# A change to a kernel

A Trainium2 kernel in raw Bass. Each change is traced through the code before it is run; then its result is given, and at the end why.

## The inputs

From the reference program:

~~~python
D_MODEL = 1024
BATCH = 1
SEQ = 256
DEPTH = 2
N_A_LAYERS = max(1, DEPTH // 2)
N_B_LAYERS = DEPTH - N_A_LAYERS
RMS_EPS = 1e-6
NEG_INF = -1e30
MLSTM_HEADS = 4
MLSTM_V_DIM = D_MODEL // MLSTM_HEADS
MLSTM_QK_DIM = MLSTM_V_DIM // 2
MLSTM_CHUNK = 64
GATE_SOFTCAP = 15.0
NSA_HEADS = 16
NSA_HEAD_DIM = D_MODEL // NSA_HEADS
NSA_KV_GROUPS = 4
NSA_GROUP_SIZE = NSA_HEADS // NSA_KV_GROUPS
CMP_BLOCK = 32
CMP_STRIDE = 16
SEL_BLOCK = 64
SEL_TOPK = 16
WINDOW = 512
Q_BLOCK = 128
FORCED_SCORE = 1e6
ROPE_THETA = 500000.0
ROPE_DIM = NSA_HEAD_DIM // 4
MOE_GROUPS = 4
MOE_EXPERTS_PER_GROUP = 8
MOE_EXPERTS = MOE_GROUPS * MOE_EXPERTS_PER_GROUP
MOE_TOPK = 2
MOE_HIDDEN = D_MODEL // 4
kernel_name = 'yoco_mlstm_nsa_hier_moe'
~~~

The reference program's inputs, by name, type and shape:

~~~text
x: float32 [1, 256, 1024]
mlstm_norm: float32 [1, 1024]
mlstm_w_in: float32 [1, 1024, 3080]
mlstm_gate_bias: float32 [1, 8]
mlstm_head_norm: float32 [1, 1024]
mlstm_w_out: float32 [1, 1024, 1024]
kv_norm: float32 [1024]
kv_w: float32 [1024, 1536]
cmp_pe_k: float32 [32, 64]
cmp_w1_k: float32 [2048, 64]
cmp_w2_k: float32 [64, 64]
cmp_pe_v: float32 [32, 64]
cmp_w1_v: float32 [2048, 64]
cmp_w2_v: float32 [64, 64]
nsa_norm: float32 [1, 1024]
nsa_w_q: float32 [1, 1024, 1072]
nsa_w_out: float32 [1, 1024, 1024]
moe_norm: float32 [2, 1024]
moe_w_group: float32 [2, 1024, 4]
moe_b_group: float32 [2, 4]
moe_w_router: float32 [2, 1024, 32]
moe_b_router: float32 [2, 32]
moe_w_gate: float32 [2, 32, 1024, 256]
moe_w_up: float32 [2, 32, 1024, 256]
moe_w_down: float32 [2, 32, 256, 1024]
final_norm: float32 [1024]
~~~

## The kernel

This version passes the check below. Parts that the changes do not touch are left out, as marked.

~~~python
from contextlib import ExitStack
import numpy as np
import concourse.bass as bass
from concourse import mybir
P = 128
D = 1024
S = 256
T = S // P
KT = D // P
EPS = 1e-6
NEG = -1e30
MH, MDK, MDV = 4, 128, 256
SOFTCAP = 15.0
NGATE = 2 * MH
O_GATES = 2 * MH * MDK + 2 * MH * MDV
NH, DH, NG = 16, 64, 4
# ... lines 17 to 25 left out
NE = MG * ME
# ... lines 27 to 29 left out
SLOTS = 2 * S
# ... lines 31 to 34 left out
LC = 512
LOAD = KT * LC
RING = 6
L_A, L_AOUT = 0, 6
L_MOE = (8, 64)
L_KV0, L_CMP, L_KV1, L_Q, L_NOUT = 56, 57, 58, 60, 62
N_LOADS = 112
# ... lines 42 to 48 stand in the diff
    LANDED.append(_count[_n % RING])
def constants():
    f32 = np.float32
# ... lines 52 to 68 left out
        "before": row < col, "ones": np.ones((P, P)), "iota": np.tile(np.arange(SLOTS), (P, 1)),
# ... lines 70 to 75 left out
    at, place = 0, {}
    for name, a in parts.items():
        place[name] = (at, at + a.shape[1])
        at += a.shape[1]
    return np.ascontiguousarray(np.concatenate([np.asarray(a, f32) for a in parts.values()], 1)), place
def build(nc, x, mlstm_norm, mlstm_w_in, mlstm_gate_bias, mlstm_head_norm, mlstm_w_out, kv_norm, kv_w,
# ... lines 82 to 88 stand in the diff
    with ctx:
        def sb(name, shape, dt=fp32):
# ... lines 91 to 103 stand in the diff
            return const[:, place[name][0]:place[name][1]]
# ... lines 105 to 109 left out
        G_A, G_HEAD, G_KV, G_Q, G_MOE = 0, 1, 2, 3, 4
# ... lines 111 to 122 left out
        def cut(a, b, shape=None, parts=P):
            v = area[0:parts, a:b]
            if shape:
                v = v.rearrange(shape[0], **shape[1])
            return v
        qkT = cut(0, 2048, ("p (u t) -> p u t", {"t": S}))
        vA = cut(2048, 4096, ("p (t h v) -> p t h v", {"t": T, "h": MH}))
        og = cut(4096, 6144, ("p (t h v) -> p t h v", {"t": T, "h": MH}))
        EA = cut(6144, 6912, ("p (b n) -> p b n", {"b": 2}))
        PA = cut(6912, 7680, ("p (b n) -> p b n", {"b": 2}))
        gA = [cut(7680 + i * S, 7680 + (i + 1) * S, parts=MH) for i in range(8)]
# ... lines 134 to 141 left out
        KV = cut(0, 3072, ("p (t u n) -> p t u n", {"t": T, "u": 6}))
        QT = cut(3072, 7168, ("p (a r j t) -> p a r j t", {"a": 2, "r": 2, "j": HG}))
        KTn = cut(7168, 8192, ("p (b a t) -> p b a t", {"b": 2, "a": 2}))
        QN = cut(8192, 10240, ("p (t a j r d) -> p t a j r d", {"t": T, "a": 2, "j": HG, "r": 2}))
# ... lines 146 to 161 left out
        nmax = sb("nmax", [P, NBUF, 2])
# ... lines 163 to 169 stand in the diff
        hid = cut(8448, 8704)
        hidT = cut(8704, 8960, ("p (f n) -> p f n", {"f": FT}))
        g1, g2 = cut(8960, 9216), cut(9216, 9472)
        diag = cut(9472, 10496, ("p (t i n) -> p t i n", {"t": T, "i": 4}))
# ... lines 174 to 184 left out
        first = sb("first", [P, NE])
# ... lines 186 to 191 left out
        ex7 = [cut(11520 + 256 * i, 11520 + 256 * i + MAX_EXTRA * NE, ("p (x e) -> p x e", {"e": NE})) for i in range(3)]
        exr = [sb(f"exr{i}", [P, MAX_EXTRA]) for i in range(5)]
        gfin = cut(0, 1024)
# ... lines 195 to 200 stand in the diff
        gfin_in = sem("gfin_in")
        out_done = sem("out_done")
        h_ready = sem("h_ready")
        sq_ready = sem("sq_ready")
        ms_ready = sem("ms_ready")
        rstd_ready = sem("rstd_ready")
        xs_ready = sem("xs_ready")
        xt_done = sem("xt_done")
        xt_ready = sem("xt_ready")
        dve_step = sem("dve_step")
        act_step = sem("act_step")
        const_ready = sem("const_ready")
        dve_final = sem("dve_final")
        terms = sem("terms")
        neghalf_ready = sem("neghalf_ready")
        mgate_done, mgate_ready, mgateT_done, tanh_ready = map(sem, ("mgate_done", "mgate_ready", "mgateT_done", "tanh_ready"))
        logf_ready, am_ready, col_done, col_ready = map(sem, ("logf_ready", "am_ready", "col_done", "col_ready"))
        em_ready = sem("em_ready")
        projA_read = sem("projA_read")
        og_ready = sem("og_ready")
        eA_done, eA_ready, sA_done, pA_ready, numA_done = map(sem, ("eA_done", "eA_ready", "sA_done", "pA_ready", "numA_done"))
        ssA_ready, uA_ready, powA_ready, hsA_ready, hsT_done, hsT_ready = map(sem, (
            "ssA_ready", "uA_ready", "powA_ready", "hsA_ready", "hsT_done", "hsT_ready"))
        projN_read = sem("projN_read")
        ngate_done, ngate_exp, ngate_read = map(sem, ("ngate_done", "ngate_exp", "ngate_read"))
        cT_done, cT_ready, c1_ready, c1_exp, c1s_ready, c2_done, c2_ready, kcT_done, kcT_ready = map(sem, (
# ... lines 227 to 230 left out
        sN_done, mN_ready, eN_ready, pN_ready, ptN_done, ptN_v, ptN_a, oN_done, oN_read = map(sem, (
# ... lines 232 to 234 left out
        sel_ready, diag_ready, bcast_done, bcast_ready, table_ready = map(sem, (
            "sel_ready", "diag_ready", "bcast_done", "bcast_ready", "table_ready"))
        gather_done, gather_v, gather_a, pad_ready = map(sem, ("gather_done", "gather_v", "gather_a", "pad_ready"))
        win_ready, silu_ready, hid_ready, hT_done, hT_ready, y_v, y_a, gt_ready, comb_done = map(sem, (
            "win_ready", "silu_ready", "hid_ready", "hT_done", "hT_ready", "y_v", "y_a", "gt_ready", "comb_done"))
        extra = [{n: sem(f"x_{n}{layer}") for n in ("step", "table", "w", "win", "up", "silu", "hid", "hT_done",
# ... lines 241 to 245 left out
        def columns(n):
            return ring[:, n % RING, :].rearrange("p (k c) -> p k c", k=KT)
        def pair_up(n):
            return ring[:, n % RING, :].rearrange("p (r k f) -> p r k f", r=2, k=KT)
        def pair_down(n):
# ... lines 251 to 256 stand in the diff
            for t in range(T):
# ... lines 258 to 262 left out
            def load(n, src):
                if n >= RING:
                    sp.wait_ge(used, 2 * (n - RING + 1))
                sp.dma_start(columns(n), src).then_inc(load_in[n % RING], 16)
            def load_moe(layer):
                base = L_MOE[layer]
                def turn(i):
                    for j in range(TURN):
                        e = (i * TURN + j) * 2
                        for m, w in enumerate((moe_w_gate, moe_w_up, moe_w_down)):
                            n = base + 3 * j + m
                            sp.wait_ge(used, 2 * (n - RING + 1) + 2 * RING * i)
                            if m == 2:
                                src = w[layer, ds(e, 2)].rearrange("r (f p) d -> p r f d", p=P)
                                sp.dma_start(pair_down(n), src).then_inc(load_in[n % RING], 16)
                            else:
                                src = w[layer, ds(e, 2)].rearrange("r (p k) f -> p r (k f)", k=KT)
# ... lines 280 to 322 left out
        def _(pool):
# ... lines 324 to 333 left out
                               neghalf[:, :], ALU.pow).then_inc(powA_ready, 1)
# ... lines 335 to 345 stand in the diff
            rms(4)
        @block.scalar
        def _(act):
# ... lines 349 to 364 left out
            for dst, src in smalls:
                act.dma_start(dst, src).then_inc(small_in, 16)
            def squares(n):
                for t in range(T):
                    if n == 0:
                        act.wait_ge(x_in[t], 16)
                    else:
# ... lines 372 to 388 stand in the diff
            for hd in range(MH):
# ... lines 390 to 392 left out
                act.activation(EA[:, hd % 2, 0:S], bank[hd % 2][:, 0:S], ACT.Exp, bias=a_col[:, 0, hd:hd + 1]).then_inc(eA_ready, 1)
                act.activation(EA[:, hd % 2, S:S + P], bank[hd % 2][:, S:S + P], ACT.Exp, bias=a_col[:, 1, hd:hd + 1]).then_inc(eA_ready, 1)
            for hd in range(MH):
                for t in range(T):
# ... lines 397 to 404 stand in the diff
                act.activation(one[5][:, :], one[4][:, :], ACT.Exp).then_inc(route_exp2, 1)
                for k in range(1, KT, 2):
                    act.wait_ge(gather_done, KT * layer + k + 1)
                    act.activation(Xs[:, k, 0:SLOTS], bank[k % 4][:, :], ACT.Copy,
                                   scale=gains[:, G_MOE + layer, k:k + 1]).then_inc(gather_a, 1)
# ... lines 410 to 414 left out
                def window(i, j, first):
                    if not first:
                        act.wait_ge(used, base + 6 * (j - 2) + 4 + 6 * TURN * i)
                    for r in range(2):
                        start = act.value_load(table[0:1, ds((i * TURN + j) * 2 + r, 1)], min_val=0, max_val=SLOTS)
                        act.activation(xwin[:, j % 2, r, :, :], Xs[:, :, ds(start, WIN)], ACT.Copy).then_inc(win_ready, 1)
                def turn(i, first=False, last=False):
                    for j in range(TURN):
                        if not (last and j == TURN - 1):
                            window(i, j + 1, first and j + 1 < 2)
                        at = base + 6 * j + 6 * TURN * i
# ... lines 426 to 440 left out
                with act.If(n_top > WIN):
                    act.wait_ge(q["table"], 1)
                    act.wait_ge(comb_done, p0 + PAIRS)
                    def again(j):
                        start = act.value_load(table[0:1, ds(j + T_XFIRST, 1)], min_val=0, max_val=SLOTS)
                        act.activation(xwin[:, 0, 0, :, :], Xs[:, :, ds(start, WIN)], ACT.Copy).then_inc(q["win"], 1)
# ... lines 447 to 449 left out
                        act.activation(hidT[:, :, 0:WIN], bank[7][:, 0:FT * P].rearrange("p (f n) -> p f n", f=FT)[:, :, 0:WIN], ACT.Copy).then_inc(q["hT"], 1)
                    again(0)
                    with act.Fori(1, MAX_EXTRA) as j:
# ... lines 453 to 466 stand in the diff
                    dst, src = KTn[:, 1, :, :], bank[1][:, :]
                else:
                    dst, src = QT[DH:P, (i - 2) // 2, 1, 2 * (i % 2):2 * (i % 2) + 2, :], bank[i % 4][DH:P, :]
                act.activation(dst, src.rearrange("p (a t) -> p a t", a=2), ACT.Copy).then_inc(qkT_a, 1)
# ... lines 471 to 481 left out
            def evac(u):
# ... lines 483 to 486 left out
                act.activation(PTn[:, u % 4, 0:n], bank[2 + u % 2][:, 0:n], ACT.Copy).then_inc(ptN_a, 1)
            exps(0)
            exps(1)
            for u in range(T * NH):
# ... lines 491 to 496 stand in the diff
        def _(dve):
# ... lines 498 to 502 left out
            def scale_rows(n):
                dve.wait_ge(sq_ready, T * (n + 1))
                dve.tensor_scalar(ms[:, :], sq[:, :], 1.0 / D, EPS, ALU.mult, ALU.add).then_inc(ms_ready, 1)
                dve.wait_ge(rstd_ready, n + 1)
                if n < 4:
                    for t in range(T):
                        dve.tensor_scalar(xs[:, t, :, :], h[:, t, :].rearrange("p (q k) -> p k q", k=KT),
                                          rstd[:, t:t + 1], None, ALU.mult).then_inc(xs_ready, 1)
            def evac_xT(done, gain_of):
                for b in range(4):
                    dve.wait_ge(xt_done, done + b + 1)
                    for i, g in enumerate(gain_of):
# ... lines 515 to 543 stand in the diff
            step(dve.tensor_tensor_scan(gA[4], ones_row, gA[3], 0.0, ALU.mult, ALU.add))
            step(dve.scalar_tensor_tensor(gA[5], gA[0], SOFTCAP, gA[4], ALU.mult, ALU.subtract))
# ... lines 546 to 553 stand in the diff
            for hd in range(MH):
                dve.wait_ge(eA_ready, 2 * hd + 2)
                dve.wait_ge(sA_done, hd + 1)
# ... lines 557 to 562 stand in the diff
            den = bank[3][:, 16:24].rearrange("p (t h) -> p t h", t=T)
# ... lines 564 to 567 left out
            dve.wait_ge(ssA_ready, T * MH)
# ... lines 569 to 575 left out
            for t in range(T):
                for hd in range(MH):
                    step(dve.scalar_tensor_tensor(tmpA[:, t, hd, :], og[:, t, hd, :], 1.0,
                                                  bank[4 + hd][:, t * MDV:(t + 1) * MDV], ALU.add, ALU.mult))
# ... lines 580 to 585 stand in the diff
                                  gains[:, G_HEAD, 2 * b:2 * b + 2].rearrange("p (k o) -> p k o", o=1).to_broadcast([P, 2, S]),
# ... lines 587 to 595 stand in the diff
                step(dve.tensor_tensor(key, vals, top.rearrange("p (t o) -> p t o", o=1).to_broadcast([P, T, n]), ALU.is_ge))
                step(dve.tensor_tensor(key, key, c("desc")[:, 0:n].rearrange("p (o n) -> p o n", o=1).to_broadcast([P, T, n]), ALU.mult))
                step(dve.tensor_reduce(one[9][:, :], key, AX.X, ALU.max))
                step(dve.tensor_tensor(onehot, key, one[9][:, :].rearrange("p (t o) -> p t o", o=1).to_broadcast([P, T, n]), ALU.is_ge))
# ... lines 600 to 605 stand in the diff
                first_max(lg[:, :, 0:MG], one[0][:, :], r4[0][:, :, :], r4[1][:, :, :], MG)
                dve.tensor_tensor(gexp[:, :, :], lg[:, :, 0:MG], one[0][:, :].rearrange("p (t o) -> p t o", o=1).to_broadcast([P, T, MG]),
                                  ALU.subtract).then_inc(route_sub, 1)
# ... lines 609 to 617 left out
                dve.tensor_tensor(one[4][:, :], one[2][:, :], one[1][:, :], ALU.subtract).then_inc(route_sub2, 1)
# ... lines 619 to 697 left out
            def extras(layer, q, weights_of):
# ... lines 699 to 733 left out
                def again(j):
                    at = [0]
# ... lines 736 to 754 left out
            dve.memset(cT[:, :, NG, :], 0.0).then_inc(dve_step, 1)
# ... lines 756 to 762 stand in the diff
                    rotate(KV[:, t, 2 * m, :].rearrange("p (g d) -> p g d", g=NG), t)
                else:
                    ins.then_inc(projN_read, 1)
            def rotate(x4, t):
# ... lines 767 to 772 left out
                dve.tensor_tensor(rb[:, :, HALF:ROPE], x4[:, :, 0:HALF], sin[:, :, HALF:ROPE], ALU.mult).then_inc(dve_step, 1)
# ... lines 774 to 779 stand in the diff
            for b in range(2):
                for half in range(2):
                    dve.wait_ge(cT_done, 2 * b + half + 1)
                    dve.tensor_copy(cT[:, b, 2 * half:2 * half + 2, :],
# ... lines 784 to 789 stand in the diff
# ... lines 790 to 793 left out
# ... lines 794 to 807 stand in the diff
            dve.tensor_tensor(kcn[:, :, 0:ROPE], ra, rb, ALU.add).then_inc(c2_ready, 1)
# ... lines 809 to 820 stand in the diff
                        step(dve.tensor_scalar(x4, src[:, r, :, :], float(DH) ** -0.5, None, ALU.mult))
# ... lines 822 to 827 left out
            for i in (0, 2, 3, 4, 5):
                dve.wait_ge(qkT_done, i + 1)
                if i == 0:
                    dst, src = KTn[:, 0, :, :], bank[0][:, :]
                else:
                    dst, src = QT[0:DH, (i - 2) // 2, 0, 2 * (i % 2):2 * (i % 2) + 2, :], bank[i % 4][0:DH, :]
                dve.tensor_copy(dst, src.rearrange("p (a t) -> p a t", a=2)).then_inc(qkT_v, 1)
# ... lines 835 to 865 left out
            def read_outputs(b):
                dve.wait_ge(oN_done, 4 * (b + 1))
                dve.tensor_copy(xT[0][:, 4 * (b % 2):4 * (b % 2) + 4, b // 2 * P:(b // 2 + 1) * P],
                                bank[4 + b % 2][:, :].rearrange("p (m t) -> p m t", m=4)).then_inc(oN_read, 1)
# ... lines 870 to 876 left out
            for u in range(T * NH):
# ... lines 878 to 880 left out
# ... lines 881 to 886 stand in the diff
# ... lines 887 to 890 left out
        def _(pe):
            mm = nc.tensor.matmul
            def transposes(src, n_ready, ready, done):
                pe.wait_ge(ready, n_ready)
                for b in range(4):
                    for k in (2 * b, 2 * b + 1):
                        for t in range(T):
# ... lines 898 to 912 stand in the diff
            for t in range(T):
                for k in range(KT):
                    ins = mm(bank[0][:, t * NGATE:(t + 1) * NGATE], xT[0][:, k, t * P:(t + 1) * P], w_mgate[:, k, :],
# ... lines 916 to 938 stand in the diff
                                              ident[0:MH, 0:MH])
            ins.then_inc(col_done, 1)
            pe.wait_ge(const_ready, 3)
            sel = c("sel").rearrange("p (h m) -> p h m", h=MH)
            def exponents(hd):
# ... lines 944 to 946 left out
                mm(b[:, 0:S], sel[0:MH, hd, :], gA[6][:, 0:S], start=True, stop=True)
# ... lines 948 to 957 stand in the diff
                if hd:
                    pe.wait_ge(pA_ready, hd)
                mm(bank[2][:, 0:S], qkT[:, MH + hd, 0:P], qkT[:, hd, :], start=True, stop=True)
                mm(bank[2][:, S:S + P], qkT[:, MH + hd, P:S], qkT[:, hd, P:S], start=True, stop=True).then_inc(sA_done, 1)
                pe.wait_ge(pA_ready, hd + 1)
                p = PA[:, hd % 2, :]
                for t, tiles in ((0, [(0, 0)]), (1, [(P, 0), (S, 1)])):
# ... lines 965 to 967 left out
                    for n, (at, s) in enumerate(tiles):
                        ins = mm(bank[3][:, 16 + t * MH + hd:17 + t * MH + hd], p[:, at:at + P], ones[:, 0:1],
# ... lines 970 to 978 stand in the diff
                pe.wait_ge(xt_ready, (8, 20)[layer])
                for t in range(T):
                    for k in range(KT):
# ... lines 982 to 986 left out
                mm(bank[5][:, 0:NE], before, hot[2][:, 0, :], start=True, stop=True)
                mm(bank[5][:, NE:2 * NE], ones, hot[2][:, 0, :], start=True, stop=False)
                mm(bank[5][:, NE:2 * NE], before, hot[2][:, 1, :], start=False, stop=True)
# ... lines 990 to 1000 stand in the diff
                    mm(bank[6 + t][:, :], ones, diag[:, t, :, :].rearrange("p i n -> p (i n)"), start=True, stop=True).then_inc(bcast_done, 1)
# ... lines 1002 to 1082 left out
                        again(j)
# ... lines 1084 to 1090 stand in the diff
                    for g in (2 * half, 2 * half + 1):
                        for t in range(T):
                            ins = nc.tensor.transpose(bank[2 * b + half][0:DH, (g % 2) * S + t * P:(g % 2) * S + (t + 1) * P],
# ... lines 1094 to 1100 left out
            for b in range(2):
                w = ring[0:DH, L_CMP % RING, b * 2048:(b + 1) * 2048].rearrange("d (l f) -> d l f", l=CB)
                for l in range(CB):
# ... lines 1104 to 1117 stand in the diff
                                          kcn[:, 2 * a:2 * a + 2, :].rearrange("p g d -> p (g d)"), ident[0:NCMP, 0:NCMP])
            ins.then_inc(kcT_done, 1)
            for t in range(T):
                for k in range(KT):
                    ins = mm(bank[0][:, t * 64:t * 64 + NBR * NH], xT[1][:, k, t * P:(t + 1) * P], w_ngate[:, k, :],
# ... lines 1123 to 1129 stand in the diff
                if i >= 4:
                    pe.wait_ge((qkT_v, qkT_a)[i - 4], 1)
                if i == 2:
                    pe.wait_ge(projN_read, 14)
                for m in range(2):
                    for t in range(T):
                        if i < 2:
                            src = KV[:, t, 2 + 2 * i, m * P:(m + 1) * P]
                        else:
                            a, j = (i - 2) // 2, 2 * (i % 2) + m
                            src = QN[:, t, a, j, :, :].rearrange("p r d -> p (r d)")
# ... lines 1141 to 1203 left out
                turned(u)
# ... lines 1205 to 1211 stand in the diff
        'cmp_pe_k', 'cmp_w1_k', 'cmp_w2_k', 'cmp_pe_v', 'cmp_w1_v', 'cmp_w2_v', 'nsa_norm', 'nsa_w_q', 'nsa_w_out',
# ... lines 1213 to 1231 left out
~~~

## The check

Each version is built for the chip and then run in the instruction-level simulator with its race detector on. The run must end, and the outputs must be finite and agree with the reference within bounds. A version can fail by a data race, a semaphore race, a deadlock, NaN or inf, wrong values, a read of memory that it has not written, or a refusal by the build. The simulator fills memory that was never written with NaN and refuses most reads of bytes that still belong to an earlier tile.

## Change 1, to the kernel above

~~~diff
--- before.py
+++ after.py
@@ -42,7 +42,11 @@
 PAIRS = NE // 2
 TURN = 2
 TURNS = PAIRS // TURN
+AREA = 16384
 KEY = S
+SPLIT = list(range(L_A, L_AOUT + 2)) + [L_KV0, L_KV1, L_KV1 + 1, L_Q, L_Q + 1, L_NOUT, L_NOUT + 1]
+X_A, X_AOUT, X_KV, X_Q, X_NOUT = range(5)
+QUARTERS = 4
 LANDED, _count = [], [0] * RING
 for _n in range(N_LOADS):
     _count[_n % RING] += 2 if _n == L_CMP else 1
@@ -82,7 +86,7 @@
           cmp_pe_k, cmp_w1_k, cmp_w2_k, cmp_pe_v, cmp_w1_v, cmp_w2_v, nsa_norm, nsa_w_q, nsa_w_out,
           moe_norm, moe_w_group, moe_b_group, moe_w_router, moe_b_router, moe_w_gate, moe_w_up,
           moe_w_down, final_norm, consts, out, place, n_const):
-    fp32, bf16, i32 = mybir.dt.float32, mybir.dt.bfloat16, mybir.dt.int32
+    fp32, bf16, i32, fp32r = mybir.dt.float32, mybir.dt.bfloat16, mybir.dt.int32, mybir.dt.float32r
     ALU, ACT, AX = mybir.AluOpType, mybir.ActivationFunctionType, mybir.AxisListType
     ds = bass.ds
     ctx = ExitStack()
@@ -91,13 +95,30 @@
             return ctx.enter_context(nc.sbuf_tensor(name, shape, dt))
         def sem(name):
             return ctx.enter_context(nc.semaphore(name))
+        def twin(name, at, shape):
+            with ExitStack() as around:
+                if at:
+                    around.enter_context(nc.sbuf_tensor(f"before_{name}", [P, at], fp32))
+                return around.enter_context(nc.sbuf_tensor(name, [P] + shape, fp32r))
+        XS_AT = RING * LOAD
+        AREA_AT = XS_AT + T * D
+        ring_r = [twin(f"ring_r{i}", i * LOAD, [KT, LC]) for i in range(RING)]
+        xs_r = twin("xs_r", XS_AT, [T, KT, P])
+        hi_A, hi_N = twin("hi_A", AREA_AT + 11776, [KT, LC]), twin("hi_N", AREA_AT + 3072, [KT, LC])
+        xs_wide = twin("xs_wide", XS_AT, [KT, S])
+        x_lo_A, x_lo_kv = twin("x_lo_A", AREA_AT + 9728, [KT, S]), twin("x_lo_kv", AREA_AT + 14336, [KT, S])
+        x_hi_q, x_lo_q = twin("x_hi_q", AREA_AT + 10240, [KT, S]), twin("x_lo_q", AREA_AT + 12288, [KT, S])
+        x_hi, x_lo = (xs_wide, xs_wide, xs_wide, x_hi_q, xs_wide), (x_lo_A, x_lo_A, x_lo_kv, x_lo_q, x_lo_kv)
+        xg_hi = twin("xg_hi", AREA_AT + 5632, [T, KT, P])
+        Sel = twin("Sel", AREA_AT + 4608, [T, SLOTS])
+        ring = sb("ring", [P, RING, LOAD])
+        xs = sb("xs", [P, T, KT, P])
+        area = sb("area", [P, AREA])
         const = sb("const", [P, n_const])
-        ring = sb("ring", [P, RING, LOAD])
         h = sb("h", [P, T, D])
-        xs = sb("xs", [P, T, KT, P])
         xT = [sb(f"xT{i}", [P, KT, S]) for i in range(2)]
-        area = sb("area", [P, 16384])
         bank = [ctx.enter_context(nc.psum_tensor(f"bank{i}", [P, 512], fp32)) for i in range(8)]
+        A_BANK = (4, 0, 4, 0, 2, 4)
         C_BANK = (2, 3, 7)
         S_BANK = (0, 1, 6)
         def c(name):
@@ -163,7 +184,6 @@
         lsum = sb("lsum", [P, NBUF, 2])
         ncoef = sb("ncoef", [P, NBUF, 2])
         Xs = cut(0, 4608, ("p (k n) -> p k n", {"k": KT}))
-        Sel = cut(4608, 5632, ("p (t n) -> p t n", {"t": T}))
         Y = cut(5632, 7680, ("p (b n) -> p b n", {"b": 2}))
         GT = cut(7680, 8192, ("p (b n) -> p b n", {"b": 2}))
         sg = cut(8192, 8448)
@@ -195,6 +215,8 @@
         res = cut(1024, 3072, ("p (t n) -> p t n", {"t": T}))
         load_in = [sem(f"load_in{i}") for i in range(RING)]
         used = sem("used")
+        hi_ready, parts_ready, mid_used, xh_ready, xl_ready, xg_ready, xgl_ready = map(sem, (
+            "hi_ready", "parts_ready", "mid_used", "xh_ready", "xl_ready", "xg_ready", "xgl_ready"))
         x_in = [sem(f"x_in{t}") for t in range(T)]
         early_in = sem("early_in")
         small_in = sem("small_in")
@@ -251,6 +273,32 @@
             return ring[:, n % RING, :].rearrange("p (r f d) -> p r f d", r=2, f=FT)
         def arrived(eng, n, turn=0):
             eng.wait_ge(load_in[n % RING], 16 * LANDED[n] + 16 * turn)
+        def hi_of(i):
+            n = SPLIT[i]
+            return (hi_A if n < L_AOUT + 2 else hi_N), ring_r[n % RING]
+        KQ = KT // QUARTERS
+        def hi_quarter(act, i, q):
+            ks, n = slice(q * KQ, (q + 1) * KQ), SPLIT[i]
+            arrived(act, n)
+            if i and q % 2:
+                act.wait_ge(used, 2 * SPLIT[i - 1] + q // 2 + 1)
+            elif i:
+                act.wait_ge(mid_used, 2 * (i - 1) + q // 2 + 1)
+            act.activation(hi_of(i)[0][:, ks, :], columns(n)[:, ks, :], ACT.Copy).then_inc(hi_ready, 1)
+        def lo_quarter(dve, i, q):
+            ks, n = slice(q * KQ, (q + 1) * KQ), SPLIT[i]
+            dve.wait_ge(hi_ready, QUARTERS * i + q + 1)
+            dve.tensor_tensor(hi_of(i)[1][:, ks, :], columns(n)[:, ks, :], hi_of(i)[0][:, ks, :],
+                              ALU.subtract).then_inc(parts_ready, 1)
+        def x_quarters(eng, i, xt, lo, waits):
+            for q in range(QUARTERS):
+                ks = slice(q * KQ, (q + 1) * KQ)
+                if lo:
+                    eng.wait_ge(xh_ready, QUARTERS * i + q + 1)
+                    eng.tensor_tensor(x_lo[i][:, ks, :], xt[:, ks, :], x_hi[i][:, ks, :], ALU.subtract).then_inc(xl_ready, 1)
+                else:
+                    eng.wait_ge(*waits(q))
+                    eng.activation(x_hi[i][:, ks, :], xt[:, ks, :], ACT.Copy).then_inc(xh_ready, 1)
         block = ctx.enter_context(nc.Block())
         @block.sync
         def _(sp):
@@ -335,11 +383,11 @@
             rms(1)
             rms(2)
             pool.wait_ge(rstd_ready, 3)
+            pool.wait_ge(used, 2 * (L_Q + 2))
             pool.memset(QT[DH:P, :, 0, :, :], 0.0).then_inc(qpad_ready, 1)
             pool.wait_ge(qpad_ready, 1)
             pool.memset(QT[0:DH, :, 1, :, :], 0.0).then_inc(qpad_ready, 1)
             pool.wait_ge(qpad_ready, 2)
-            pool.wait_ge(used, 2 * (L_CMP + 1))
             pool.memset(PcT[:, :, :], 0.0).then_inc(cpad_ready, 1)
             pool.wait_ge(cpad_ready, 2)
             rms(3)
@@ -372,17 +420,27 @@
                         act.wait_ge(h_ready, 4 * n)
                     act.activation(xs[:, t, :, :].rearrange("p k q -> p (k q)"), h[:, t, :], ACT.Square,
                                    accum_out=sq[:, t:t + 1]).then_inc(sq_ready, 1)
+            def hi_all(i):
+                for q in range(QUARTERS):
+                    hi_quarter(act, i, q)
             squares(0)
+            act.wait_ge(xt_done, 4)
+            x_quarters(act, X_A, xT[0], False, lambda q: (xt_ready, q + 1))
+            hi_all(0)
+            hi_all(1)
+            hi_all(2)
             act.wait_ge(mgateT_done, 4)
-            act.activation(gA[0], bank[1][0:MH, 0:S], ACT.Tanh, scale=1.0 / SOFTCAP).then_inc(act_step, 1)
-            act.activation(gA[1], bank[1][0:MH, S:2 * S], ACT.Tanh, scale=1.0 / SOFTCAP).then_inc(act_step, 1)
+            act.activation(gA[0], bank[7][0:MH, 0:S], ACT.Tanh, scale=1.0 / SOFTCAP).then_inc(act_step, 1)
+            act.activation(gA[1], bank[7][0:MH, S:2 * S], ACT.Tanh, scale=1.0 / SOFTCAP).then_inc(act_step, 1)
             act.wait_ge(act_step, 2)
             act.activation(gA[2], gA[1], ACT.Exp, scale=-SOFTCAP).then_inc(act_step, 1)
             act.wait_ge(act_step, 3)
             act.activation(gA[3], gA[2], ACT.Ln, bias=1.0).then_inc(logf_ready, 1)
+            for i in range(3, 6):
+                hi_all(i)
             for n in range(4):
-                act.wait_ge(used, 2 * 4 + n + 1)
-                act.activation(og[:, n % 2, n // 2 * 2:n // 2 * 2 + 2, :], bank[4 + n][:, :].rearrange("p (h v) -> p h v", h=2),
+                act.wait_ge(used, 2 * (5 + n // 2))
+                act.activation(og[:, n % 2, n // 2 * 2:n // 2 * 2 + 2, :], bank[A_BANK[4 + n // 2] + n % 2][:, :].rearrange("p (h v) -> p h v", h=2),
                                ACT.Tanh, scale=0.5).then_inc(og_ready, 1)
             act.wait_ge(col_ready, 2)
             act.activation(em_col[:, :, :], em_col[:, :, :], ACT.Exp, scale=-1.0).then_inc(em_ready, 1)
@@ -397,8 +455,15 @@
                     act.wait_ge(numA_done, hd + 1)
                     act.activation(tmpA[:, t, hd, :], bank[4 + hd][:, t * MDV:(t + 1) * MDV], ACT.Square,
                                    accum_out=ssA[:, t, hd:hd + 1]).then_inc(ssA_ready, 1)
+                hi_quarter(act, 6, hd)
+            act.wait_ge(hsT_done, 4)
+            x_quarters(act, X_AOUT, xT[0], False, lambda q: (hsT_ready, q + 1))
+            hi_all(7)
             def moe(layer):
                 squares(2 * layer + 1)
+                for t in range(T):
+                    act.wait_ge(xs_ready, T * (2 * layer + 1) + t + 1)
+                    act.activation(xg_hi[:, t, :, :], xs[:, t, :, :], ACT.Copy).then_inc(xg_ready, 1)
                 act.wait_ge(route_sub, layer + 1)
                 act.activation(gexp[:, :, :], gexp[:, :, :], ACT.Exp).then_inc(route_exp, 1)
                 act.wait_ge(route_sub2, layer + 1)
@@ -453,14 +518,23 @@
                         again(j)
             moe(0)
             squares(2)
+            act.wait_ge(xt_done, 12)
+            x_quarters(act, X_KV, xT[0], False, lambda q: (xt_ready, 8 + 2 * q + 1))
+            hi_all(8)
+            hi_all(9)
             act.wait_ge(c1_ready, 1)
             act.activation(c1e[:, :], c1[:, :], ACT.Exp, scale=-1.0).then_inc(c1_exp, 1)
             act.wait_ge(c1_ready, 2)
             act.activation(c1e[:, :], c1[:, :], ACT.Exp, scale=-1.0).then_inc(c1_exp, 1)
+            hi_all(10)
+            act.wait_ge(used, 2 * (L_CMP + 1))
+            x_quarters(act, X_Q, xT[1], False, lambda q: (xt_ready, 16))
+            hi_all(11)
             act.wait_ge(ngate_done, 1)
             act.activation(ngate[:, :, :, :].rearrange("p t h b -> p t (h b)"),
                            bank[0][:, 0:2 * 64].rearrange("p (t n) -> p t n", t=T)[:, :, 0:NBR * NH],
                            ACT.Exp, scale=-1.0).then_inc(ngate_exp, 1)
+            hi_all(12)
             for i in range(1, 6):
                 act.wait_ge(qkT_done, i + 1)
                 if i == 1:
@@ -491,6 +565,9 @@
                 if u + 2 < T * NH:
                     exps(u + 2)
                 evac(u)
+            x_quarters(act, X_NOUT, xT[0], False, lambda q: (oN_read, 3 + q // 2))
+            hi_all(13)
+            hi_all(14)
             moe(1)
             squares(4)
         @block.vector
@@ -515,29 +592,39 @@
                         dve.tensor_tensor(xT[i][:, 2 * b:2 * b + 2, :], bank[b][:, :].rearrange("p (k t) -> p k t", k=2),
                                           gains[:, g, 2 * b:2 * b + 2].rearrange("p (k o) -> p k o", o=1).to_broadcast([P, 2, S]),
                                           ALU.mult).then_inc(xt_ready, 1)
+            def lo_all(i):
+                for q in range(QUARTERS):
+                    lo_quarter(dve, i, q)
             scale_rows(0)
             dve.wait_ge(early_in, 16 * N_EARLY)
             evac_xT(0, [G_A])
+            x_quarters(dve, X_A, xT[0], True, None)
+            lo_all(0)
             dve.wait_ge(mgate_done, 1)
             dve.tensor_tensor(gpre[:, :, :], bank[0][:, 0:T * NGATE].rearrange("p (t n) -> p t n", t=T),
                               b_mgate[:, :].rearrange("p (o n) -> p o n", o=1).to_broadcast([P, T, NGATE]),
                               ALU.add).then_inc(mgate_ready, 1)
             def evac_projA(u):
-                dve.wait_ge(used, u + 1)
-                src = bank[4 + u % 4][:, :].rearrange("p (a n) -> p a n", a=2)
-                if u < 2:
-                    ins = dve.tensor_copy(qkT[:, 2 * u:2 * u + 2, :], src)
-                elif u < 4:
-                    ins = dve.tensor_scalar(qkT[:, 2 * u:2 * u + 2, :], src, float(MDK) ** -0.5, None, ALU.mult)
-                else:
-                    ins = dve.tensor_copy(vA[:, u % 2, 2 * (u // 2 - 2):2 * (u // 2 - 2) + 2, :], src)
-                ins.then_inc(projA_read, 1)
-            for u in range(4):
-                evac_projA(u)
+                dve.wait_ge(used, 2 * u + 2)
+                for hd in range(MH if u < 2 else 0):
+                    dst, src = qkT[:, MH * u + hd, :], bank[A_BANK[u] + hd][:, 0:S]
+                    if u == 0:
+                        ins = dve.tensor_copy(dst, src)
+                    else:
+                        ins = dve.tensor_scalar(dst, src, float(MDK) ** -0.5, None, ALU.mult)
+                    ins.then_inc(projA_read, 1)
+                for t in range(T if u >= 2 else 0):
+                    dve.tensor_copy(vA[:, t, 2 * (u - 2):2 * (u - 2) + 2, :],
+                                    bank[A_BANK[u] + t][:, :].rearrange("p (a n) -> p a n", a=2)).then_inc(projA_read, 1)
+            lo_all(1)
+            evac_projA(0)
+            lo_all(2)
+            evac_projA(1)
             dve.wait_ge(small_in, 16 * N_SMALL)
             dve.tensor_copy(ident_b[:, :], ident).then_inc(const_ready, 1)
             dve.tensor_copy(mask_qb[:, :], c("mask_q")).then_inc(const_ready, 1)
             dve.tensor_copy(mask_kb[:, :], c("mask_k")).then_inc(const_ready, 1)
+            lo_all(3)
             ones_row = c("ones_s")[0:MH, :]
             dve.wait_ge(logf_ready, 1)
             step(dve.tensor_scalar(gA[3], gA[3], -1.0, None, ALU.mult))
@@ -546,8 +633,10 @@
             step(dve.tensor_tensor_scan(gA[6], ones_row, gA[5], 0.0, ALU.mult, ALU.max))
             step(dve.tensor_tensor(gA[7], gA[4], gA[6], ALU.add))
             dve.tensor_scalar(gA[6], gA[6], -1.0, None, ALU.mult).then_inc(am_ready, 1)
-            for u in range(4, 8):
-                evac_projA(u)
+            evac_projA(2)
+            lo_all(4)
+            evac_projA(3)
+            lo_all(5)
             dve.wait_ge(col_done, 1)
             dve.tensor_copy(a_col[:, :, :], bank[3][:, 0:8].rearrange("p (t h) -> p t h", t=T)).then_inc(col_ready, 1)
             dve.tensor_copy(em_col[:, :, :], bank[3][:, 8:16].rearrange("p (t h) -> p t h", t=T)).then_inc(col_ready, 1)
@@ -557,6 +646,8 @@
                 if hd >= 2:
                     dve.wait_ge(numA_done, hd - 1)
                 dve.tensor_tensor(PA[:, hd % 2, :], bank[2][:, 0:S + P], EA[:, hd % 2, :], ALU.mult).then_inc(pA_ready, 1)
+            for q in range(3):
+                lo_quarter(dve, 6, q)
             dve.wait_ge(og_ready, 4)
             dve.wait_ge(em_ready, 1)
             dve.wait_ge(numA_done, MH)
@@ -580,6 +671,7 @@
                     q = MDV // KT
                     dve.tensor_scalar(xs[:, t, :, hd * q:(hd + 1) * q], tmpA[:, t, hd, :].rearrange("p (q k) -> p k q", k=KT),
                                       cA[:, t, hd:hd + 1], None, ALU.mult).then_inc(hsA_ready, 1)
+            lo_quarter(dve, 6, 3)
             for b in range(4):
                 dve.wait_ge(hsT_done, b + 1)
                 dve.tensor_tensor(xT[0][:, 2 * b:2 * b + 2, :], bank[b][:, :].rearrange("p (k t) -> p k t", k=2),
@@ -587,9 +679,11 @@
                                   ALU.mult).then_inc(hsT_ready, 1)
             def add_out(first):
                 for u in range(4):
-                    dve.wait_ge(used, 2 * first + u + 1)
+                    dve.wait_ge(used, 2 * (first + u // 2) + 2)
                     rows = h[:, u % 2, u // 2 * LC:(u // 2 + 1) * LC]
                     dve.tensor_tensor(rows, bank[4 + u][:, :], rows, ALU.add).then_inc(h_ready, 1)
+            x_quarters(dve, X_AOUT, xT[0], True, None)
+            lo_all(7)
             add_out(L_AOUT)
             def first_max(vals, top, onehot, key, n):
                 step(dve.tensor_reduce(top, vals, AX.X, ALU.max))
@@ -600,6 +694,9 @@
             def moe(layer):
                 scale_rows(2 * layer + 1)
                 evac_xT((4, 12)[layer], [G_MOE + layer])
+                for t in range(T):
+                    dve.wait_ge(xg_ready, T * layer + t + 1)
+                    dve.tensor_tensor(xs_r[:, t, :, :], xs[:, t, :, :], xg_hi[:, t, :, :], ALU.subtract).then_inc(xgl_ready, 1)
                 dve.wait_ge(route_done, layer + 1)
                 step(dve.tensor_tensor(lg[:, :, :], bank[4][:, 0:128].rearrange("p (t n) -> p t n", t=T)[:, :, 0:NR],
                                        b_route[:, layer:layer + 1, :].to_broadcast([P, T, NR]), ALU.add))
@@ -756,7 +853,7 @@
             steps[0] += 1
             def evac_kv(m, t):
                 n = (L_KV0, L_KV1, L_KV1 + 1)[m]
-                dve.wait_ge(used, 2 * n + t + 1)
+                dve.wait_ge(used, 2 * n + 2)
                 ins = dve.tensor_copy(KV[:, t, 2 * m:2 * m + 2, :], bank[(4, 4, 6)[m] + t][:, :].rearrange("p (u n) -> p u n", u=2))
                 if m:
                     step(ins)
@@ -774,6 +871,8 @@
                 steps[0] += 3
                 dve.wait_ge(dve_step, steps[0])
                 dve.tensor_tensor(x4[:, :, 0:ROPE], ra, rb, ALU.add).then_inc(projN_read, 1)
+            x_quarters(dve, X_KV, xT[0], True, None)
+            lo_all(8)
             for t in range(T):
                 evac_kv(0, t)
             dve.wait_ge(dve_step, steps[0])
@@ -784,6 +883,7 @@
                                     bank[2 * b + half][0:DH, :].rearrange("p (g t) -> p g t", g=2)).then_inc(cT_ready, 1)
             dve.wait_ge(cT_done, 5)
             dve.tensor_copy(cT[:, :, NG, 0:CB], bank[6][0:DH, 0:2 * CB].rearrange("p (b l) -> p b l", b=2)).then_inc(cT_ready, 1)
+            lo_all(9)
             for b in range(2):
                 dve.wait_ge(used, 2 * L_CMP + b + 1)
                 if b:
@@ -794,14 +894,15 @@
                 step(dve.tensor_scalar(c1e[:, :], c1e[:, :], 1.0, None, ALU.add))
                 step(dve.reciprocal(c1e[:, :], c1e[:, :]))
                 dve.tensor_tensor(c1s[b][:, :], c1[:, :], c1e[:, :], ALU.mult).then_inc(c1s_ready, 1)
-            for m in (1, 2):
-                for t in range(T):
-                    evac_kv(m, t)
+            lo_all(10)
+            for t in range(T):
+                evac_kv(1, t)
+            x_quarters(dve, X_Q, xT[1], True, None)
             dve.wait_ge(c2_done, 1)
             step(dve.tensor_copy(kcn[:, :, :], bank[0][0:NCMP, 0:NG * DH].rearrange("p (g d) -> p g d", g=NG)))
             bc = lambda name: c(name)[0:NCMP, :].rearrange("p (o n) -> p o n", o=1).to_broadcast([NCMP, NG, ROPE])
             ra, rb = rope_a[0:NCMP, :, :], rope_b[0:NCMP, :, :]
-            dve.wait_ge(projN_read, 6)
+            dve.wait_ge(projN_read, 4)
             step(dve.tensor_tensor(ra, kcn[:, :, 0:ROPE], bc("ccos"), ALU.mult))
             step(dve.tensor_tensor(rb[:, :, 0:HALF], kcn[:, :, HALF:ROPE], bc("csin")[:, :, 0:HALF], ALU.mult))
             step(dve.tensor_tensor(rb[:, :, HALF:ROPE], kcn[:, :, 0:HALF], bc("csin")[:, :, HALF:ROPE], ALU.mult))
@@ -809,12 +910,16 @@
             dve.wait_ge(c2_done, 2)
             dve.wait_ge(cpad_ready, 1)
             dve.tensor_copy(vcn[0:NCMP, :, :], bank[1][0:NCMP, 0:NG * DH].rearrange("p (g d) -> p g d", g=NG)).then_inc(c2_ready, 1)
+            lo_all(11)
+            dve.wait_ge(c2_ready, 1)
+            for t in range(T):
+                evac_kv(2, t)
             dve.wait_ge(kcT_done, 1)
             dve.tensor_copy(kcT[:, :, :], bank[2][:, 0:2 * NCMP].rearrange("p (a n) -> p a n", a=2)).then_inc(kcT_ready, 1)
-            dve.wait_ge(c2_ready, 1)
+            lo_all(12)
             for u in range(2):
                 for t in range(T):
-                    dve.wait_ge(used, 2 * (L_Q + u) + t + 1)
+                    dve.wait_ge(used, 2 * (L_Q + u) + 2)
                     src = bank[4 + 2 * u + t][:, :].rearrange("p (r j d) -> p r j d", r=2, j=HG)
                     for r in range(2):
                         x4 = QN[:, t, u, :, r, :]
@@ -881,6 +986,9 @@
                 if u % 8 == 3 and u > 8:
                     read_outputs(u // 8 - 1)
             read_outputs(3)
+            x_quarters(dve, X_NOUT, xT[0], True, None)
+            lo_all(13)
+            lo_all(14)
             add_out(L_NOUT)
             moe(1)
             scale_rows(4)
@@ -898,15 +1006,25 @@
                             last = nc.tensor.transpose(bank[b][:, (k % 2) * S + t * P:(k % 2) * S + (t + 1) * P],
                                                        src[:, t, k, :], ident)
                     last.then_inc(done, 1)
-            def rows(n, xt, b, free=None):
-                w = columns(n)
-                arrived(pe, n)
-                for t in range(T):
-                    if free:
-                        free(t)
-                    for k in range(KT):
-                        ins = mm(bank[b + t][:, :], xt[:, k, t * P:(t + 1) * P], w[:, k, :], start=(k == 0), stop=(k == KT - 1))
-                    ins.then_inc(used, 1)
+            def split_steps(i, x, each):
+                for k in range(KT):
+                    if k % KQ == 0:
+                        pe.wait_ge(xl_ready, QUARTERS * x + k // KQ + 1)
+                        pe.wait_ge(parts_ready, QUARTERS * i + k // KQ + 1)
+                    ins = each(k)
+                    if k % KQ == KQ - 1:
+                        ins.then_inc(used if k // KQ % 2 else mid_used, 1)
+            def rows(i, x, b, free=None):
+                w_hi, w_lo = hi_of(i)
+                def each(k):
+                    for t in range(T):
+                        if free and k == 0:
+                            free(t)
+                        at = slice(t * P, (t + 1) * P)
+                        for m, (xp, w) in enumerate(((x_hi[x], w_hi), (x_hi[x], w_lo), (x_lo[x], w_hi))):
+                            ins = mm(bank[b + t][:, :], xp[:, k, at], w[:, k, :], start=(k == 0 and m == 0), stop=(k == KT - 1 and m == 2))
+                    return ins
+                split_steps(i, x, each)
             pe.wait_ge(early_in, 16 * N_EARLY)
             transposes(xs, 2, xs_ready, xt_done)
             pe.wait_ge(xt_ready, 4)
@@ -916,23 +1034,27 @@
                              start=(k == 0), stop=(k == KT - 1))
             ins.then_inc(mgate_done, 1)
             for u in range(2):
-                arrived(pe, u)
-                w = columns(u)
-                for hd in range(MH):
-                    for k in range(KT):
-                        ins = mm(bank[4 + 2 * u + hd // 2][:, (hd % 2) * S:(hd % 2 + 1) * S], w[:, k, hd * P:(hd + 1) * P], xT[0][:, k, :],
-                                 start=(k == 0), stop=(k == KT - 1))
-                    if hd % 2:
-                        ins.then_inc(used, 1)
+                w_hi, w_lo = hi_of(u)
+                def heads_step(k):
+                    for hd in range(MH):
+                        at = slice(hd * P, (hd + 1) * P)
+                        for m, (w, xp) in enumerate(((w_hi, x_hi[X_A]), (w_lo, x_hi[X_A]), (w_hi, x_lo[X_A]))):
+                            ins = mm(bank[A_BANK[u] + hd][:, 0:S], w[:, k, at], xp[:, k, :],
+                                     start=(k == 0 and m == 0), stop=(k == KT - 1 and m == 2))
+                    return ins
+                split_steps(u, X_A, heads_step)
                 if u == 0:
                     pe.wait_ge(mgate_ready, 1)
+                else:
+                    pe.wait_ge(projA_read, 4)
                     for i in range(2):
                         for t in range(T):
-                            nc.tensor.transpose(bank[1][0:MH, i * S + t * P:i * S + (t + 1) * P],
+                            nc.tensor.transpose(bank[7][0:MH, i * S + t * P:i * S + (t + 1) * P],
                                                 gpre[:, t, i * MH:(i + 1) * MH], ident).then_inc(mgateT_done, 1)
             for u in range(2, 6):
-                rows(u, xT[0], 4 + 2 * (u % 2), lambda t: pe.wait_ge(projA_read, 2 * (u - 2) + t + 1))
+                rows(u, X_A, A_BANK[u], lambda t: pe.wait_ge(projA_read, (4, 8, 8, 10)[u - 2]))
             pe.wait_ge(am_ready, 1)
+            pe.wait_ge(og_ready, 2)
             for i, g in enumerate((gA[5], gA[7])):
                 for t in range(T):
                     ins = nc.tensor.transpose(bank[3][:, 8 * i + MH * t:8 * i + MH * (t + 1)], g[:, t * P:(t + 1) * P],
@@ -948,10 +1070,10 @@
                 mm(b[:, 0:P], ident_b[:, :], mask_kb[:, :], start=False, stop=True, skip_group_check=True)
                 mm(b[:, S:S + P], sel[0:MH, hd, :], gA[6][:, P:S], start=True, stop=True)
                 mm(b[:, S:S + P], ident_b[:, :], mask_kb[:, :], start=False, stop=True, skip_group_check=True).then_inc(eA_done, 1)
+            pe.wait_ge(projA_read, 12)
             exponents(0)
             pe.wait_ge(col_ready, 2)
             pe.wait_ge(og_ready, 4)
-            pe.wait_ge(projA_read, 8)
             for hd in range(MH):
                 if hd + 1 < MH:
                     exponents(hd + 1)
@@ -970,9 +1092,8 @@
                                  start=(n == 0), stop=(n == t))
                 ins.then_inc(numA_done, 1)
             transposes(xs, T * MH, hsA_ready, hsT_done)
-            pe.wait_ge(hsT_ready, 4)
             for u in range(2):
-                rows(L_AOUT + u, xT[0], 4 + 2 * u)
+                rows(6 + u, X_AOUT, 4 + 2 * u)
             def moe(layer):
                 g = G_MOE + layer
                 transposes(xs, 2 * (2 * layer + 2), xs_ready, xt_done)
@@ -990,11 +1111,14 @@
                 mm(bank[5][:, 2 * NE:3 * NE], ones, hot[2][:, 0, :], start=True, stop=False)
                 mm(bank[5][:, 2 * NE:3 * NE], ones, hot[2][:, 1, :], start=False, stop=True).then_inc(rank_done, 1)
                 pe.wait_ge(sel_ready, 2 * (layer + 1))
+                pe.wait_ge(xgl_ready, T * (layer + 1))
                 for k in range(KT):
                     if k >= 4:
                         pe.wait_ge(*((gather_a, 4 * layer + (k - 4) // 2 + 1) if k % 2 else (gather_v, 4 * layer + (k - 4) // 2 + 1)))
                     for t in range(T):
-                        ins = mm(bank[k % 4][:, :], xs[:, t, k, :], Sel[:, t, :], start=(t == 0), stop=(t == T - 1))
+                        for m, rows_of in enumerate((xg_hi, xs_r)):
+                            ins = mm(bank[k % 4][:, :], rows_of[:, t, k, :], Sel[:, t, :], start=(t == 0 and m == 0),
+                                     stop=(t == T - 1 and m == 1))
                     ins.then_inc(gather_done, 1)
                 pe.wait_ge(diag_ready, 4 * T * (layer + 1))
                 for t in range(T):
@@ -1084,7 +1208,7 @@
             moe(0)
             transposes(xs, 6, xs_ready, xt_done)
             pe.wait_ge(xt_ready, 16)
-            rows(L_KV0, xT[0], 4)
+            rows(8, X_KV, 4)
             pe.wait_ge(projN_read, 2)
             for b in range(2):
                 for half in range(2):
@@ -1104,14 +1228,14 @@
                     ins = mm(bank[6 + b][0:DH, 0:(NG + 1) * NCMP].rearrange("p (g n) -> p g n", g=NG + 1), w[:, l, :],
                              cT[:, b, :, l:l + CS * (NCMP - 1) + 1:CS], start=(l == 0), stop=(l == CB - 1))
                 ins.then_inc(used, 1)
-            rows(L_KV1, xT[0], 4)
+            rows(9, X_KV, 4)
             for b in range(2):
                 pe.wait_ge(c1s_ready, b + 1)
                 for g in range(NG):
                     ins = mm(bank[b][0:NCMP, g * DH:(g + 1) * DH], c1s[b][:, g * NCMP:(g + 1) * NCMP], w_cmp2[:, b, :],
                              start=True, stop=True)
                 ins.then_inc(c2_done, 1)
-            rows(L_KV1 + 1, xT[0], 6)
+            rows(10, X_KV, 6)
             pe.wait_ge(c2_ready, 2)
             for a in range(2):
                 ins = nc.tensor.transpose(bank[2][:, a * NCMP:(a + 1) * NCMP],
@@ -1123,7 +1247,7 @@
                              start=(k == 0), stop=(k == KT - 1))
             ins.then_inc(ngate_done, 1)
             for u in range(2):
-                rows(L_Q + u, xT[1], 4 + 2 * u, lambda t: pe.wait_ge(projN_read, 2 * u + t + 3))
+                rows(11 + u, X_Q, 4 + 2 * u, lambda t: pe.wait_ge(projN_read, 2 * u + t + 3))
             pe.wait_ge(kcT_ready, 1)
             pe.wait_ge(ngate_exp, 1)
             for i in range(6):
@@ -1205,7 +1329,7 @@
             outputs(T * NH // 2 - 1)
             pe.wait_ge(oN_read, 4)
             for u in range(2):
-                rows(L_NOUT + u, xT[0], 4 + 2 * u)
+                rows(13 + u, X_NOUT, 4 + 2 * u)
             moe(1)
 N_EARLY, N_SMALL = 4, 19
 _INS = ['x', 'mlstm_norm', 'mlstm_w_in', 'mlstm_gate_bias', 'mlstm_head_norm', 'mlstm_w_out', 'kv_norm', 'kv_w',
~~~

### Trace

1. The diff in order, without judgement.
- Constants: AREA, SPLIT (15 split weight loads: 0 to 7, 56, 58, 59, 60, 61, 62, 63), X_A to X_NOUT, QUARTERS=4.
- Allocation: `twin` fp32r aliases over ring, xs and area; ring, xs and area move to the front. A_BANK appears and Sel becomes a twin.
- Seven new semaphores; helpers hi_quarter, lo_quarter, x_quarters.
- Pool: the `used` wait moves ahead of the QT memsets and becomes `2 * (L_Q + 2)`.
- Act: hi_all and x_quarters calls, tanh from bank 7, og from A_BANK banks, xg_hi copies.
- DVE: lo_all calls, new evac_projA, add_out and evac_kv thresholds, evac_kv(2) moved, projN_read 6 becomes 4.
- PE: three-product `rows` and heads, new bank waits, two-part gather.

2. Are the aliases at the stated addresses? Twins are made and released before any lasting SBUF tensor of the printed code. Ring then takes 6·4096=24576 words, xs 2048, area 16384. XS_AT=24576 and AREA_AT=26624 match. Ring_r[i] starts at i·4096. The highest twin ends at 26624+14336+2048=43008 words, 172032 bytes, below about 208 KiB. Lasting sizes are unchanged. Sel is 2·512=1024 words at area 4608, its old range.

3. Are the new operands legal? Act and DVE write fp32r SBUF tiles. PE takes fp32r on both sides in every new product. Heads stream 256 columns into one bank, rows and gather 512 columns, one bank each. The in-place `lo` subtraction reads and writes the same element, so direction does not matter. Each accumulation group has a bank to itself: `start` only at k=0, m=0, and `stop` at k=7, m=2. In the gather, start is t=0, m=0 and stop is t=1, m=1. Legal as printed.

4. Do used and mid_used still count properly? KQ=2. Quarters 0 and 2 increment mid_used, 1 and 3 increment used, so each load still gives two `used`. For i=1, the hi quarters wait mid_used 1, used 1, mid_used 2, used 2. For i=9 they wait mid_used 17, used 113, mid_used 18, used 114, which are the quarters of load 56. For i=14: mid_used 27, used 125, and so on. The hi buffer is never rewritten under PE. DVE's read of the old quarter precedes parts_ready, which PE waited for. Consumers of finished results now need both increments: `2*u+2`, `2*n+2`, `2 * (first + u // 2) + 2`; for add_out(6) these are 14, 14, 16, 16. Consistent.

5. mLSTM banks. Banks 4-7 take u=0. Banks 0-3 take u=1; bank 0 held the gate product, and PE waits `mgate_ready, 1` after u=0. Could the gate transposes in bank 7 hit head 3 of u=0? `pe.wait_ge(projA_read, 4)` closes that. Row waits are 4 (banks 4, 5), 8 (0, 1), 8 (2, 3), 10 (4, 5 after evac_projA(2)). Total reads are 4+4+2+2=12, and exponents wait 12 before using banks 0 and 1. The column transposes into bank 3 wait `og_ready, 2`, which is act's read of banks 2 and 3. Bank 2 and banks 4-7 follow og_ready 4. Act's bank 7 tanh precedes those in its queue and completes through act_step 2. No conflict.

6. mLSTM deadlock? PE u=0 needs lo_all(0), which DVE reaches before mgate_done. Act hi_all(1) needs u=0. DVE lo_all(1), then evac_projA(0), gives projA_read 4 before DVE stops in lo_all(2). Act hi_all(2) needs only u=1's products. PE then transposes the gates, act runs them and starts hi_all(3). DVE reaches lo_all(3) before logf_ready. PE u=4 needs lo_all(4), after am_ready and evac_projA(2), both satisfiable. hi_all(5) precedes og on act and needs u=4 only; PE waits for og only after u=5. In the heads loop act issues hi quarter 6 after numA_done hd+1. DVE asks for three of them after its PA loop, and the fourth after hs. No cycle.

7. xs as x_hi: X_A overwrites it after xt_done 4; X_AOUT after hsT_done 4. Does dropping `hsT_ready, 4` on PE lose an order? xl_ready depends on xh_ready, which depends on hsT_ready q+1, each on act. That chain also completes DVE's own xT writes before its subtraction. The next squares waits for h_ready 4, after load 7's products. Closed. x_lo_A starts at 9728, where gA ends, and hi_A ends at 15872. tmpA's placement is left out.

8. MoE. xs_ready thresholds are 3, 4 then 7, 8, matching n=1 and n=3. DVE overwrites xs with lo only after evac_xT has seen all PE transposes and after xg_ready. PE waits `xgl_ready, T * (layer + 1)`. Sel is complete at sel_ready. xg_hi shares 5632 to 7680 with Y; its writers are left out, though every window needs all gathered columns. After MoE, hi_N crosses Xs and Y, but act's squares(2) waits h_ready 8 first.

9. KV and Q order. X_KV waits 9, 11, 13, 15: evac_xT increments i=0 before i=1 per b, so quarter q of xT[0] is the (8+2q+1)th. lo_all(9) precedes c1 on DVE; act hi_all(9) needs only load 56. hi_all(10) follows the second c1 exponential, and PE gets to load 58 independently. DVE then lo_all(10), evac_kv(1), X_Q. PE's load 59 follows c1s_ready 2, which frees banks 6 and 7. hi_all(11) needs load 59's products, whose parts are ready. DVE issues both c2_ready increments before lo_all(11), so PE passes c2_ready 2. hi_all(12) waits ngate_exp, which PE supplies after the kcT transposes; PE then runs load 60 with projN_read 3, 4 and load 61 with 5, 6. evac_kv(2) precedes lo_all(12). No cycle.

10. Is the kcn rope sharing scratch with the moved evac_kv(2)? Before kcn, projN_read is 2+2=4, matching the new wait. Afterwards `dve.wait_ge(c2_ready, 1)` completes the kcn addition that reads the scratch. Total projN_read is 4+2+8=14, as PE wants.

11. QT is words 3072 to 7168, exactly hi_N. The pool memset now waits used 124, load 61's last product. Does that trap someone? DVE needs cpad_ready 1 before vcn, which PE needs before load 60. The pool's PcT memset comes after used 124, and then the pool waits for 2, so another increment must exist. Its line is left out; the original's separate threshold of 1 for vcn is consistent with an earlier pad memset. This is the riskiest wait for deadlock. No printed line places that increment behind used 124.

12. Does x_hi_q (10240 to 12288) or x_lo_q collide with compression data? The writes wait `used, 2 * (L_CMP + 1)`, ending cT reads. c1s is read later by PE and its address is left out. X_NOUT waits oN_read 3, 3, 4, 4: quarters 0 and 1 need blocks b=0 and 2, quarters 2 and 3 need b=1 and 3. Correct; QT is dead by then, so hi_N is free.

13. Values: hi·hi + hi·lo + lo·hi drops only lo·lo, far below ordinary bounds. The gather multiplies both parts by 0 or 1.

14. Forecast: no printed line leads to a failure. The riskiest new access is hi_N over QT, closed by `pool.wait_ge(used, 2 * (L_Q + 2))`. The remaining risk is the left-out placements (c1s, tmpA) and the first cpad_ready increment. A pass is expected.

Verdict before the run: it passes the check (chance of passing: 77 in 100).

### Result

The version passed the check.

## Why change 1 passed

A near version failed with a data race:

~~~text
PsumBankConflict: PSUM bank conflict (core 0): DVE READ(bank4) and the earlier PE WRITE(bank4) both use PSUM bank 4, partitions 0-31, and nothing orders them: the earlier instruction is PE instruction #157 and engine DVE is only synchronized with PE instructions through #128.
Prior Instruction I-3283 :  PE Matmult wait:S[parts_ready]>=6 out=[dt.float32@bank4_set+256:[[512, 128], [1, 256]]] in=[dt.float32r@xs_wide_set+512:[[2048, 128], [1, 256]], dt.float32r@hi_A_set+1024:[[4096, 128], [1, 128]]] start_tensor_calc=False stop_tensor_calc=False tile_size=(128, 128) tile_position=(0, 0) 
[cut]
~~~

From that version to this one (the hunks that bear on the fault; 5 others are left out):

~~~diff
--- before.py
+++ after.py
@@ -119,5 +119,5 @@
         xT = [sb(f"xT{i}", [P, KT, S]) for i in range(2)]
         bank = [ctx.enter_context(nc.psum_tensor(f"bank{i}", [P, 512], fp32)) for i in range(8)]
-        A_BANK = (4, 4, 2, 4, 6, 4)
+        A_BANK = (4, 0, 4, 0, 2, 4)
         C_BANK = (2, 3, 7)
         S_BANK = (0, 1, 6)
@@ -607,5 +608,5 @@
                 dve.wait_ge(used, 2 * u + 2)
                 for hd in range(MH if u < 2 else 0):
-                    dst, src = qkT[:, MH * u + hd, :], bank[4 + hd][:, u * S:(u + 1) * S]
+                    dst, src = qkT[:, MH * u + hd, :], bank[A_BANK[u] + hd][:, 0:S]
                     if u == 0:
                         ins = dve.tensor_copy(dst, src)
@@ -1038,5 +1040,5 @@
                         at = slice(hd * P, (hd + 1) * P)
                         for m, (w, xp) in enumerate(((w_hi, x_hi[X_A]), (w_lo, x_hi[X_A]), (w_hi, x_lo[X_A]))):
-                            ins = mm(bank[4 + hd][:, u * S:(u + 1) * S], w[:, k, at], xp[:, k, :],
+                            ins = mm(bank[A_BANK[u] + hd][:, 0:S], w[:, k, at], xp[:, k, :],
                                      start=(k == 0 and m == 0), stop=(k == KT - 1 and m == 2))
                     return ins
@@ -1044,12 +1046,14 @@
                 if u == 0:
                     pe.wait_ge(mgate_ready, 1)
+                else:
+                    pe.wait_ge(projA_read, 4)
                     for i in range(2):
                         for t in range(T):
-                            nc.tensor.transpose(bank[1][0:MH, i * S + t * P:i * S + (t + 1) * P],
+                            nc.tensor.transpose(bank[7][0:MH, i * S + t * P:i * S + (t + 1) * P],
                                                 gpre[:, t, i * MH:(i + 1) * MH], ident).then_inc(mgateT_done, 1)
-            rows(2, X_A, A_BANK[2])
-            for u in range(3, 6):
-                rows(u, X_A, A_BANK[u], lambda t: pe.wait_ge(projA_read, 12 if u == 5 else 8))
+            for u in range(2, 6):
+                rows(u, X_A, A_BANK[u], lambda t: pe.wait_ge(projA_read, (4, 8, 8, 10)[u - 2]))
             pe.wait_ge(am_ready, 1)
+            pe.wait_ge(og_ready, 2)
             for i, g in enumerate((gA[5], gA[7])):
                 for t in range(T):
~~~

The weakest point is the start of load 1's head products, while DVE still reads load 0's results. `evac_projA(0)` comes after `lo_all(1)` on DVE, so PE already has load 1's parts and nothing makes it wait for `projA_read`. The code is safe because `A_BANK = (4, 0, 4, 0, 2, 4)` with `bank[A_BANK[u] + hd][:, 0:S]` puts load 0 in banks 4 to 7 and load 1 in banks 0 to 3. Bank 0's gate product was read before `mgate_ready`, and banks 1 to 3 were read before `xt_ready` 4. Banks 4 and 5 are written again only after `projA_read` 4, and bank 7's gate transposes wait for the same count.

The near version wrote `bank[4 + hd][:, u * S:(u + 1) * S]`. The message's PE write to `bank4_set+256`, with `parts_ready` at 6 and operands at +512 and +1024, is load 1, head 0, k=2: quarter 1 of i=1 gives 4+1+1=6. The DVE read is likely `evac_projA(0)` on columns 0 to 255 of that bank. The columns are disjoint, but the message counts by bank and partitions. The PSUM page states the same rule for bank and quadrant, with `PSUM_COLLISION` on trn2 (near version on a chip: not run).

The trace in hindsight. The forecast was right. Step 5 decided it: load 0 in banks 4-7, load 1 in banks 0-3, row waits 4, 8, 8, 10 and 12 before the exponents all recount. It did not name `xt_ready` 4, which frees banks 1 to 3.

Step 9 is false in "hi_all(12) waits ngate_exp": `hi_all(12)` has no such wait. It is queued on act behind `act.wait_ge(ngate_done, 1)` and the activation that increments `ngate_exp`. The absence of a cycle stands.

Steps 7, 8, 11 and 12 left doubts on unprinted lines (tmpA, Y's writers, the first `cpad_ready` increment, c1s). The pass settles them for the checker; for `cpad_ready`, an increment reachable before `used` 124 must exist.

To carry over. When a change reorders matmul groups so that PE starts the next group before another engine has read the last one, check that the two groups use different PSUM banks or different 32-partition quadrants, not merely different columns, or that PE waits for the reader's semaphore or for a later one that covers the read.
